# A change to a kernel

A Trainium2 kernel in Tile. Each change is traced through the code before it is run; then its result is given, and at the end why.

## The inputs

From the reference program:

~~~python
D_MODEL = 1024
BATCH = 1
SEQ = 256
DEPTH = 1
CONV_CH = 512
CONV_WIDTH = 31
N_HEADS = 8
N_KV_HEADS = 2
HEAD_DIM = 64
WINDOW = 128
ATTN_BLOCK = 128
N_GROUPS = 4
EXPERTS_PER_GROUP = 8
N_EXPERTS = N_GROUPS * EXPERTS_PER_GROUP
EXPERT_TOP_K = 2
D_FF_EXPERT = 512
MOE_BLOCK = 128
NORM_EPS = 1e-6
Q_DIM = N_HEADS * HEAD_DIM
KV_DIM = N_KV_HEADS * HEAD_DIM
IN_COLS = 2 * CONV_CH + Q_DIM + 2 * KV_DIM + 2 * D_MODEL
GRID_W = 64
CTX_LEN = 256
EPS = 1e-6
AXIS_ROPE_DIM = HEAD_DIM // 2
ROPE_THETA = 10000.0
Q_BLOCK = 128
HY_DIM = D_MODEL // 2
HY_ORDER = 2
HY_SHORT = 3
HY_EMB_BANDS = 16
HY_EMB_DIM = 1 + 2 * HY_EMB_BANDS
HY_FFN = 64
HY_FAST_DECAY = 0.3
HY_SLOW_DECAY = 1.5
HY_TARGET = 1e-2
Q_DIM_2 = N_HEADS * HEAD_DIM
KV_DIM_2 = N_KV_HEADS * HEAD_DIM
HY_COLS = (HY_ORDER + 1) * HY_DIM
GATE_COLS = 2 * D_MODEL
IN_COLS_2 = Q_DIM_2 + 2 * KV_DIM_2 + HY_COLS + GATE_COLS
PEER_HEADS = 8
PEER_N_KEYS = 128
PEER_N_EXPERTS = PEER_N_KEYS * PEER_N_KEYS
PEER_DK = 256
def setup_inputs(seed=0):
    out = dict(first_inputs(seed))
    for name, value in second_inputs(seed + 1).items():
        if name != "x":
            out[name + "_2"] = value
    return out
def setup_inputs(seed=0):
    import zlib
    import numpy as np
    out = dict(_drawn_inputs(seed))
    spreads = {}
    factors = {'g_mix': 2.696,
     'ln_conv_b': 3.033,
     'sinks': 3.08,
     'b_group': 4.952,
     'b_expert': 3.096,
     'norm_mix_g_2': 5.067,
     'norm_ffn_g_2': 23.96,
     'q_norm_g_2': 23.706,
     'k_norm_g_2': 27.862,
     'hy_conv_b_2': 4.854,
     'hf_b1_2': 5.451,
     'hf_b2_2': 5.047,
     'hf_b3_2': 3.728,
     'hf_freq_2': 8.0,
     'final_norm_g_2': 7.849,
     'b_dw': 3.029,
     'ln_conv_g': 4.182}
    for name, (base, spread) in spreads.items():
        noise = np.random.default_rng([zlib.crc32(name.encode()), seed]).standard_normal(out[name].shape)
        drawn = base * np.exp(spread * noise) if base else spread * noise
        out[name] = __import__('jax').numpy.asarray(drawn.astype(out[name].dtype))
    for name, factor in factors.items():
        out[name] = (out[name] * factor).astype(out[name].dtype)
    return out
~~~

## The kernel

This version passes the check below. Parts that the changes do not touch are left out, as marked.

~~~python
import math
from contextlib import ExitStack
import numpy as np
import concourse.bass as bass
import concourse.tile as tile
from concourse import mybir
F32 = mybir.dt.float32
F32R = mybir.dt.float32r
BF = mybir.dt.bfloat16
I32 = mybir.dt.int32
U32 = mybir.dt.uint32
AF = mybir.ActivationFunctionType
# ... lines 13 to 16 left out
D = 1024
# ... lines 18 to 30 left out
_RV = {"sinks": (0, 8), "rb": (8, 36), "qg": (44, 64), "kg": (108, 64)}
NRV = 172
class K:
    NF = 2
    HQ = (0, 2, 3, 3)
    FA = (3, 5, 7)
    F4 = (1, 4, 7, 10, 13)
    def __init__(self, tc, A, out, dbg=None):
        self.tc, self.nc, self.A, self.out, self.dbg = tc, tc.nc, A, out, dbg or {}
        self.n = 0
    def T(self, pool, shape, dt=F32, tag=None, bufs=None):
        self.n += 1
        nm = f"{tag or 't'}_{self.n}"
        kw = {"bufs": bufs} if bufs else {}
# ... lines 45 to 71 stand in the diff
            hi, lo = o
        else:
            hi = self.T(self.hp, shp, F32R, "hi")
            lo = self.T(self.hp, shp, F32R, "lo")
        ins = self.nc.scalar.activation(hi, w, AF.Copy)
        self.last_split = self.nc.vector.tensor_tensor(lo, w, hi.bitcast(F32), op=OP.subtract)
        if self.holds:
            h = self.holds.pop(0)
            if h:
                self.after(ins, h[0])
                self.after(self.last_split, h[1])
        return hi, lo
    def after(self, ins, prev):
        self.tc.add_manual_dep(ins.ins, prev.ins.name, mybir.DependencyInfo(
            mybir.DependencyClass.NoSync, mybir.DependencyReason.DATA), reason="issue order")
    def behind(self, ins, n=12):
        for q in reversed(self.nc.cur_bb.bb.instructions):
            if q is not ins.ins and q.engine == ins.ins.engine:
# ... lines 90 to 94 left out
    def split(self, pool, src, tag, bufs=None):
        shp = list(src.shape)
        hi = self.T(pool, shp, F32R, tag + "h", bufs)
        lo = self.T(pool, shp, F32R, tag + "l", bufs)
        self.nc.scalar.activation(hi, src, AF.Copy)
        self.nc.vector.tensor_tensor(lo, src, hi.bitcast(F32), op=OP.subtract)
        return hi, lo
# ... lines 102 to 109 left out
    def rsqrt(self, pool, src, scale, shape, eps=EPS, tag=None):
        nc = self.nc
        v = self.T(pool, shape, F32, (tag or "rsq") + "v", 2)
        y = self.T(pool, shape, F32, (tag or "rsq") + "y", 2)
        nc.vector.tensor_scalar(v, src, scale, eps, op0=OP.mult, op1=OP.add)
        m = self.mhalf
        n = 1
        for s in shape[1:]:
            n *= s
        m = m[:, :n]
        if len(shape) == 3:
            m = m.rearrange("p (a b) -> p a b", a=shape[1])
# ... lines 122 to 131 left out
            nc.vector.scalar_tensor_tensor(scr, x, 1.0, x, op0=OP.mult, op1=OP.mult, accum_out=ss)
        else:
            self.last_sq = nc.scalar.activation(scr, x, AF.Square, accum_out=ss)
        if c == 0:
            nc.vector.tensor_scalar(e, ss, 1.0 / D, EPS, op0=OP.mult, op1=OP.add)
        else:
            nc.vector.tensor_scalar(v, ss, 1.0 / D, e, op0=OP.mult, op1=OP.add)
            nc.gpsimd.tensor_tensor(y, v, self.mhalf[:, 0:1], op=OP.pow)
        return self.rq[4]
    def cv(self, name, i=0, n=1):
        o, w = _CV[name]
        return self.cvt[:, o + i:o + i + n]
    def build(self):
        tc, nc, A = self.tc, self.nc, self.A
# ... lines 146 to 152 stand in the diff
            er = es.enter_context(ExitStack())
            self.rpool = lambda n: er.enter_context(tc.tile_pool(name=n, bufs=1, side="right"))
            self.wi = 0
            self.pace = self.wrap = self.pe_hold = None
            self.holds = []
            def pool(st, name, bufs=1):
                return st.enter_context(tc.tile_pool(name=name, bufs=bufs, reuse_waits="tile"))
            with ExitStack() as e1:
# ... lines 161 to 168 stand in the diff
                self.cvt = self.T(l1, [128, NCV], F32, "cv")
                nc.sync.dma_start(self.cvt, A["cvec"])
                self.ident = self.T(keep, [128, 128], F32, "ident")
                nc.scalar.dma_start(self.ident, A["ident"])
                self.mhalf = self.T(keep, [128, 32], F32, "mhalf")
                nc.vector.memset(self.mhalf, -0.5)
                nc.scalar.activation(self.T(keep, [128, 1], F32, "warm"), self.mhalf[:, 0:1], AF.Tanh)
                self.iota = self.T(keep, [128, 128], F32, "iota")
                nc.scalar.dma_start(self.iota, A["iota"].to_broadcast([128, 128]))
                self.rev4 = self.T(keep, [128, 4], F32, "rev4")
                nc.vector.tensor_scalar(self.rev4, self.iota[:, 0:4], -1.0, 4.0, op0=OP.mult, op1=OP.add)
                tri = self.T(l1, [128, 128], F32, "tri")
                nc.scalar.dma_start(tri, A["tri"])
                self.trib, self.oneb = self.T(l1, [128, 128], BF, "trib"), self.T(l1, [128, 128], BF, "oneb")
                self.tri = tri
                self.rv = self.T(l1, [128, NRV], F32, "rv")
                nc.scalar.dma_start(self.rv, A["rvec"].to_broadcast([128, NRV]))
                with ExitStack() as e2:
                    self.m1 = pool(e2, "m1")
                    self.adag = self.ada()
                    self.mix1()
                    self.ada_end()
                with ExitStack() as e2:
# ... lines 192 to 200 stand in the diff
                    self.open_bp = late
                    self.moe()
                ew.close()
# ... lines 204 to 210 stand in the diff
            with ExitStack() as e1:
                self.pb = pool(e1, "pb")
                self.rt = pool(e1, "rt")
                self.gp = pool(e1, "gp", 3)
                self.peer()
    def xT(self, pool, x3, rstd, sc, bi, tag, xr=None, f=None, both=False, x32=None, early=(0,), behind=None):
        nc = self.nc
        fpool = f or pool
        xr = x3 if xr is x3 else self.T(xr or pool, [128, 2, D], F32, "xxr")
        for t in range(2):
            iv = nc.vector.tensor_scalar(xr[:, t, :], x3[:, t, :], rstd[:, t:t + 1], None, op0=OP.mult)
            if behind:
                self.after(iv, behind)
        ia = self.last_sq
        if both:
            hl = self.T(pool, [128, 8, 2, S], F32R, tag)
            hi, lo = hl[:, :, 0], hl[:, :, 1]
        else:
            hi = self.T(pool, [128, 8, S], F32R, tag + "h")
            lo = self.T(pool, [128, 8, S], F32R, tag + "l")
        pv = [self.ps().rearrange("p (a t) -> p a t", a=2) for _ in range(4)]
# ... lines 232 to 238 left out
        holds = [(ia, iv) if e else None for e in early]
        pairs = []
        for k in range(8):
            a, p = k % 2, pv[k % 4][:, k // 4, :]
            if bi:
                if a == 0:
                    f = self.T(fpool, [128, 2, S], F32, "xf", 2)
                i0, ia = ia, nc.scalar.activation(hi[:, k, :], p, AF.Identity, scale=sc(k), bias=bi(k))
# ... lines 247 to 253 left out
                if a:
                    iv = nc.vector.tensor_tensor(lo[:, k - 1:k + 1, :], f, hi[:, k - 1:k + 1, :].bitcast(F32),
                                                 op=OP.subtract)
            else:
                ia = nc.scalar.activation(hi[:, k, :], p, AF.Copy, scale=sc(k))
                iv = nc.vector.scalar_tensor_tensor(lo[:, k, :], p, sc(k), hi[:, k, :].bitcast(F32),
# ... lines 260 to 263 left out
        if x32 is not None:
# ... lines 265 to 267 left out
        return hl if both else (hi, lo)
    def col_group(self, srcs, xh, xl):
        w = [self.wsplit(self.wload(src, [8, 128])) for src in srcs]
        p = [self.ps()[:, :S] for _ in srcs]
# ... lines 272 to 275 left out
    def col_tile4(self, src, x):
        w = self.wload(src, [8, 128])
# ... lines 278 to 284 left out
    def col_tile(self, src, xh, xl, nk=8):
        w = self.wload(src, [nk, 128])
# ... lines 287 to 298 left out
    def ada_late(self):
        if self.late:
            self.ada_part(*self.late)
        self.late = None
    def ada(self):
        nc, A, keep, l1 = self.nc, self.A, self.keep, self.l1
# ... lines 305 to 313 left out
        for b in range(4):
            w = []
            for u in range(4):
                w.append(self.wload(A["ada"][4 * b + u].rearrange("p (k c) -> p k c", k=2), [2, 512]))
# ... lines 318 to 330 left out
            self.late = b, sx
# ... lines 332 to 348 left out
    def ada_vec(self, lo, hi, n, parts=(), i0=0):
        nc, m = self.nc, self.modT
        nc.vector.tensor_tensor(m[:, lo:hi, 0:n], m[:, lo:hi, 0:n],
                                self.cv("ada_b", lo, hi - lo)[:, :, None].to_broadcast([128, hi - lo, n]), op=OP.add)
# ... lines 353 to 355 left out
    def ada_row(self):
# ... lines 357 to 359 left out
        th = self.T(self.hp, [128, D], F32, "lo")
        nc.scalar.activation(th, self.scb, AF.Tanh, scale=0.5)
        nc.vector.scalar_tensor_tensor(self.scb, th, 1.0, self.scb, op0=OP.add, op1=OP.mult)
    def ada2(self):
        nc, m = self.nc, self.modT
        for s in range(32):
            w = self.wload(self.A["adat"][s], [1024])
# ... lines 367 to 382 left out
    def mix1(self):
        nc, m1, A = self.nc, self.m1, self.A
        ws = A["ws1"]
        wi = [0]
        def nxt():
            wi[0] += 1
            return ws[wi[0] - 1]
        self.ada_on, self.ada_n, self.ada_to, self.late = False, 0, 16, None
# ... lines 391 to 393 left out
        xh, xl = self.xT(m1, self.h, rstd, lambda k: self.cv("g_mix", k), None, "x", x32=x32, early=(1,))
# ... lines 395 to 417 left out
        def pace():
            for _ in range(6):
# ... lines 420 to 439 left out
        w = self.wload(nxt().rearrange("p (k c) -> p k c", k=8), [8, 128])
# ... lines 441 to 450 left out
        for j in range(16):
            src = nxt().rearrange("p (k c) -> p k c", k=8)
            p = self.col_tile4(src, x32) if j in self.F4 else self.col_tile(src, xh, xl)
# ... lines 454 to 456 left out
        for g in (cg, self.ag):
            for _ in g:
# ... lines 459 to 463 left out
        for jj in range(4):
            for _ in range(4):
                self.ada_step()
            wa = self.wsplit(self.wload(nxt(), [1024]))
            next(lg, 0)
            for a in range(2):
                self.merge_a(2 * jj + a, wa, a, attnh, attnl, th[:, 8 + 2 * jj + a, :])
                next(lg, 0)
        for _ in lg:
            pass
        for jj in range(4):
            wc = self.wsplit(self.wload(nxt(), [1024]))
            self.ada_step()
            for a in range(2):
                j = 2 * jj + a
# ... lines 479 to 505 left out
    def tokmajor_out(self, nxt, mh, ml, fin, more):
        def part(w, kk, t, p):
            wh, wl = w
            s = slice(t * 128, (t + 1) * 128)
            for a in range(2):
                k = 2 * kk + a
                self.mm3(p[t], mh[:, k, s], ml[:, k, s], wh[:, a, :], wl[:, a, :], k == 0, k == 7)
        for c in range(2):
            p = [self.ps(), self.ps()]
            ws = []
            for kk in range(4):
                ws.append(self.wsplit(self.wload(nxt().rearrange("p (k c) -> p k c", k=2), [2, 512]),
                                      more() if kk == 3 else None))
                if kk < 2:
                    for t in range(2):
                        part(ws[kk], kk, t, p)
            for t in range(2):
                for kk in (2, 3):
                    part(ws[kk], kk, t, p)
# ... lines 525 to 570 left out
    def attn1(self, qT, kT, v):
        nc, m1, A = self.nc, self.m1, self.A
# ... lines 573 to 577 left out
        for n in range(2):
            k0 = 128 * (1 - n)
            nk = S - k0
            kt = nk // 128
            sc = self.T(m1, [128, 8, S], F32, "xxr")
            for jj in range(2):
                pp = [self.ps().rearrange("p (a k) -> p a k", a=2) for _ in range(2)]
                for a in range(2):
                    j = 2 * jj + a
# ... lines 587 to 590 left out
                for s in range(2):
                    h = 4 * s + 2 * jj
# ... lines 593 to 623 left out
            for c in range(kt):
# ... lines 625 to 633 left out
            for c in range(kt):
                for s in range(2):
                    nc.tensor.matmul(po[s * 64:(s + 1) * 64, :], v[:, c, s * 64:(s + 1) * 64],
                                     pT[:, c, 4 * s:4 * s + 4, :], start=c == 0, stop=c == kt - 1)
# ... lines 638 to 642 left out
    def moe(self):
        nc, me, A = self.nc, self.me, self.A
        h = self.h
        rstd = self.rh
        wr = self.wload(A["wr"], [8, 36])
        xT = self.T(me, [128, 8, S], F32, "XT", 2)
        pl = [self.ps(), self.ps()]
        pv = [self.ps().rearrange("p (a t) -> p a t", a=2) for _ in range(4)]
# ... lines 651 to 674 left out
        def v(shape, dt=F32):
            return self.T(me, [128] + shape, dt)
# ... lines 677 to 700 left out
        w2, w1 = v([2, 2]), v([2])
# ... lines 702 to 705 left out
        tt(w2[:, :, 0], gs, pg, op=OP.mult)
        tt(w2[:, :, 1], w2[:, :, 0], w1, op=OP.mult)
# ... lines 708 to 711 left out
        tt(W, M, w2[:, :, 0:1].to_broadcast([128, 2, 32]), op=OP.mult)
        W2 = v([2, 32])
        tt(W2, M2, w2[:, :, 1:2].to_broadcast([128, 2, 32]), op=OP.mult)
# ... lines 715 to 723 left out
        nc.tensor.matmul(pr[:, 64:96], oneb, Mb[:, 0, :], start=True, stop=False)
        nc.tensor.matmul(pr[:, 64:96], oneb, Mb[:, 1, :], start=False, stop=True)
        R = v([2, 32])
        nc.vector.scalar_tensor_tensor(R, pr[:, 0:64].rearrange("p (t e) -> p t e", t=2), 1.0, M,
                                       op0=OP.add, op1=OP.mult)
        ts(R, R, -1.0, None, op0=OP.add)
        cnt, cmax, cmi = v([32]), v([1]), v([1], I32)
        nc.vector.tensor_copy(cnt, pr[:, 64:96])
        nc.vector.tensor_reduce(cmax, cnt, axis=AX.X, op=OP.max)
        nc.vector.tensor_copy(cmi, cmax)
        self.R, self.W, self.cnt, self.cmi, self.xnh, self.xnl = R, W, cnt, cmi, xh, xl
        many = nc.values_load(cmi[0:1, 0:1], min_val=0, max_val=S)
        wg = A["w_gate"].rearrange("e (p k) f -> e p k f", p=128)
# ... lines 737 to 743 stand in the diff
            bb = nc.cur_bb
            traced = len(bb.bb.instructions)
            cur = nxt = cur or group(lo)
            sws, mid, pend, y = [], None, None, None
            for e in range(lo, hi + 1):
                if e < hi:
                    if e % 4 == 0 and e > lo:
# ... lines 751 to 757 stand in the diff
                    mid = self.expert_mid(st)
                    if pend:
                        self.combine(*pend)
                        pend = None
                    if e % 2 == 0:
                        sws.append(self.selw(cur[1], e % 4))
                    if e % 4 == 2 and e + 2 < 32:
                        nxt = group(e + 2)
                    back(e, True)
                if e > lo and e % 2 == 0:
                    if pend:
                        self.combine(*pend)
                    pend = y, sws.pop(0)
            self.combine(*pend)
            q = [i for i in bb.bb.instructions[traced:] if i.engine == mybir.EngineType.PE]
            for i, j in zip(q, q[1:]):
                self.tc.add_manual_dep(j, i.name, mybir.DependencyInfo(
                    mybir.DependencyClass.NoSync, mybir.DependencyReason.DATA), reason="issue order")
            return nxt
        bg, steps, fresh = None, 0, False
        def back(e, again=False):
            nonlocal bg, steps, fresh
            if self.wrap or steps * 3 >= (e + 1) * 4 or again and fresh:
                return
            if not bg:
                self.open_bp()
                bg = self.background()
# ... lines 785 to 802 stand in the diff
        nc.vector.tensor_tensor(self.gf2, self.gf, self.gf, op=OP.mult)
        experts(28, 32, pre, cur)
    def overflow(self, many, wg, wu, wd):
        nc, me = self.nc, self.me
        tt, ts, stt = nc.vector.tensor_tensor, nc.vector.tensor_scalar, nc.vector.scalar_tensor_tensor
        with self.tc.If(many > 64):
            cnt, iota = self.cnt, self.iota
            ov = self.T(self.hp, [128, 32, 32], F32, "hi")
            x, c0, c1, ex, oh, pr, bk = [ov[:, i, :] for i in range(7)]
            ts(x, cnt, 64.0, None, op0=OP.is_gt)
            for lim in (128.0, 192.0):
                stt(x, cnt, lim, x, op0=OP.is_gt, op1=OP.add)
            nc.vector.tensor_copy(c0, x)
# ... lines 816 to 820 left out
            for j in range(7):
# ... lines 822 to 830 left out
                ts(s8[:, 2:3], s8[:, 2:3], 1000.0, -1000.0, op0=OP.mult, op1=OP.add)
                tt(s8[:, 2:3], s8[:, 2:3], s8[:, 1:2], op=OP.subtract)
                rj, wj = [ov[:, 7 + j, 8 + 2 * i:10 + 2 * i][:, :, None] for i in range(2)]
                for t in range(2):
                    tt(pr, oh, self.R[:, t, :], op=OP.mult)
                    nc.vector.tensor_reduce(rj[:, t, :], pr, axis=AX.X, op=OP.add)
                    tt(pr, oh, self.W[:, t, :], op=OP.mult)
                    nc.vector.tensor_reduce(wj[:, t, :], pr, axis=AX.X, op=OP.add)
                ts(rj, rj, s8[:, 2:3], None, op0=OP.add)
                ei = ov[:, 7 + j, 16:17].bitcast(I32)
                nc.vector.tensor_copy(ei, s8[:, 0:1])
                e = nc.values_load(ei[0:1, 0:1], engines=[mybir.EngineType.SP], min_val=0, max_val=31)
                t = self.T(self.hp, [128, D], F32, "lo")
# ... lines 844 to 853 stand in the diff
        tt = nc.vector.tensor_tensor
        n = R4.shape[2]
        sh = [128, 2, n, 64]
        if own:
            sg, sw = [x.rearrange("p (t e s) -> p t e s", t=2, e=n) for x in own[:2]]
            XT = own[2].rearrange("p (k s) -> p k s", k=8)
        else:
            sg = self.T(me, [128, 2, 4, 64], F32R, "selg", 2)[:, :, 0:n, :]
            sw = self.T(me, [128, 2, 4, 64], F32, "selw", 2)[:, :, 0:n, :]
            XT = self.T(me, [128, 8, 256], F32, "XT", 2)[:, :, 0:64 * n]
        tt(sg, self.iota[:, None, None, 0:64].to_broadcast(sh), R4[:, :, :, None].to_broadcast(sh), op=OP.is_equal)
        tt(sw, sg.bitcast(F32), W4[:, :, :, None].to_broadcast(sh), op=OP.mult)
        for k2 in range(4):
# ... lines 867 to 874 left out
            for a in range(2):
                k = 2 * k2 + a
                self.last_act = nc.scalar.activation(XT[:, k, :], p[:, a, :], AF.Copy, scale=self.cv("g_ffn", k))
        return XT, sw
    def selw(self, sw, i, n=2):
        nc, me = self.nc, self.me
        s2 = self.T(me, [128, 2, 2, 64], F32, "sel2", 2)
        for a in range(2):
            nc.vector.tensor_copy(s2[:, :, a, :], sw[:, :, i + (1 - a if n == 2 else 0), :])
        p = self.ps().rearrange("p (o t) -> p o t", o=2)
        for o in range(2):
            for t in range(2):
                src = sw[:, t, i:i + 2, :] if o == 0 and n == 2 else s2[:, t]
                nc.tensor.transpose(p[:, o, t * 128:(t + 1) * 128], src.rearrange("p a s -> p (a s)"), self.ident)
        o = self.T(me, [128, 2, S], F32R, "selwT", 2)
        nc.vector.tensor_scalar(o, p, 0.0, None, op0=OP.not_equal)
# ... lines 891 to 907 stand in the diff
        return ex
    def expert_mid(self, ex):
        nc, me = self.nc, self.me
        p = self.ps().rearrange("p (j s) -> p j s", j=4)
        for j in range(4):
            nc.tensor.transpose(p[:, j, :], ex[:, j::4], self.ident)
        th = self.T(me, [128, 4, 64], F32, "eth")
        nc.scalar.activation(th, p[:, :, 0:64], AF.Tanh, scale=0.5)
        nc.vector.scalar_tensor_tensor(th, th, 1.0, p[:, :, 0:64], op0=OP.add, op1=OP.mult)
        m = self.T(me, [128, 4, 64], F32, "em", 2)
        nc.vector.scalar_tensor_tensor(m, th, 0.5, p[:, :, 64:128], op0=OP.mult, op1=OP.mult)
        return m
# ... lines 920 to 927 stand in the diff
        if y is None:
            y = [self.T(me, [128, 2, 512], F32R, "ey" + n) for n in "hl"]
        for s in range(2):
            r = slice(64 * (s ^ odd), 64 * (s ^ odd) + 64)
            w = sw[1][r, s:s + 1]
            nc.scalar.activation(y[0][r, s, :], p[r, :], AF.Copy, scale=w)
            nc.vector.scalar_tensor_tensor(y[1][r, s, :], p[r, :], w, y[0][r, s, :].bitcast(F32),
                                           op0=OP.mult, op1=OP.subtract)
        return y
    def combine(self, y, sw, n=2):
        nc = self.nc
        for t in range(2):
            for s in range(2):
                r = slice(0, 128) if n == 2 else slice(64 * s, 64 * s + 64)
                p = self.ps()
                for i in range(2):
                    nc.tensor.matmul(p, sw[0][r, s, t * 128:(t + 1) * 128], y[i][r, s, :], start=i == 0, stop=i == 1)
                hh = self.h[:, t, s * 512:(s + 1) * 512]
                nc.vector.tensor_tensor(hh, hh, p, op=OP.add)
    def background(self):
        nc, A, l1, hp = self.nc, self.A, self.l2, self.hp
        bp = self.bp
        tt, ts, stt = nc.vector.tensor_tensor, nc.vector.tensor_scalar, nc.vector.scalar_tensor_tensor
        kv = self.T(l1, [128, 2, 512], F32, "kv")
        self.kT2, self.v2 = kv[:, 0], kv[:, 1].rearrange("p (t c) -> p t c", t=4)
        cx, ss = [], self.T(bp, [128, 2], F32, "css")
        for t in range(2):
            c = self.T(hp, [128, D], F32, "hi")
            nc.scalar.dma_start(c, A["ctx"][t * 128:(t + 1) * 128, :])
            sq = self.T(hp, [128, D], F32, "lo")
# ... lines 958 to 966 left out
        for k2 in range(4):
            if k2 % 2 == 0:
                hc.append(self.T(hp, [128, 4, S], F32, "lo"))
# ... lines 970 to 980 left out
        for i in range(2):
            w = self.T(hp, [128, 8, 128], F32, "hi")
# ... lines 983 to 1012 left out
        for i in range(3):
# ... lines 1014 to 1018 left out
            ts(n, a, 1.0 / (2 * math.pi), 12582912.0, op0=OP.mult, op1=OP.add)
            ts(n, n, -12582912.0, None, op0=OP.add)
            stt(a, n, -6.28125, a, op0=OP.mult, op1=OP.add)
            stt(a, n, -(2 * math.pi - 6.28125), a, op0=OP.mult, op1=OP.add)
# ... lines 1023 to 1035 left out
        kfc = self.T(l1, [128, 2, 512], F32, "kfc")
        for o in range(2):
            rsk = self.T(hp, [128, 2, 512], F32, "lo")
# ... lines 1039 to 1042 left out
            w4 = self.T(hp, [64, 2, 512], F32, "hi")
            nc.scalar.dma_start(w4, A["hfw4"][:, 1024 * o:1024 * o + 1024].rearrange("p (a c) -> p a c", a=2))
            for dr in range(2):
                f = self.T(hp, [128, 2, 512], F32, "hi")
                for t in range(2):
                    p = self.ps()
                    nc.tensor.matmul(p, cur[:, t * 128:(t + 1) * 128], w4[:, dr, :], start=True, stop=True)
# ... lines 1050 to 1064 left out
            sm = self.T(hp, [128, 2, 512], F32, "lo")
            df = self.T(hp, [128, 2, 512], F32, "lo")
# ... lines 1067 to 1070 left out
            kf = [kf[i // 2][:, i % 2, :] if i < 4 else kfc[:, o] for i in range(5)]
            for i in range(5):
                src = df if i in (2, 3) else sm
                p = self.ps()
                for t in range(2):
                    nc.tensor.matmul(p, FK[:, t, i * 128:(i + 1) * 128], src[:, t, :], start=t == 0, stop=t == 1)
# ... lines 1077 to 1081 left out
    def mix2(self):
        nc, m2, A, h = self.nc, self.m2, self.A, self.h
        tt, ts, stt = nc.vector.tensor_tensor, nc.vector.tensor_scalar, nc.vector.scalar_tensor_tensor
        ws = A["ws2"]
        wi = [0]
        def nxt():
            wi[0] += 1
            return ws[wi[0] - 1]
# ... lines 1090 to 1094 left out
        for t in range(2):
            o = slice(t, t + 1)
            scr = self.T(self.hp, [128, D], F32, "lo")
# ... lines 1098 to 1107 left out
        xh, xl = self.xT(m2o, h, rs, lambda k: self.ma[:, 0, k:k + 1], lambda k: self.modT[:, k, 0:1], "x", early=(1,))
# ... lines 1109 to 1119 left out
        for u in range(4):
            wh, wl = self.wsplit(self.wload(nxt().rearrange("p (k c) -> p k c", k=2), [2, 512]))
# ... lines 1122 to 1129 left out
        for u in range(2):
            wh, wl = self.wsplit(self.wload(nxt().rearrange("p (k c) -> p k c", k=4), [4, 256]))
# ... lines 1132 to 1160 left out
        late = []
        for i in range(12):
            p = self.col_tile(nxt().rearrange("p (k c) -> p k c", k=8), xh, xl)
            if len(late) > 1 or late and i > 7:
                turn(*late.pop(0))
# ... lines 1166 to 1170 left out
            if i < 8:
                late.append((i, z))
# ... lines 1173 to 1185 left out
        for _ in ag:
# ... lines 1187 to 1189 left out
        for jj in range(4):
            wa = self.wsplit(self.wload(nxt(), [1024]))
            self.ada_step()
            for a in range(2):
                next(hg, 0)
                self.merge_a(2 * jj + a, wa, a, ah, al, th[:, 2 * jj + a, :])
        for _ in hg:
            pass
        hh, hl = self.hy
        for jj in range(4):
            wh = self.wsplit(self.wload(nxt(), [1024]))
            self.ada_step()
            for a in range(2):
                j = 2 * jj + a
                self.merge_b(j, wh, a, hh, hl, th[:, 8 + j, :], th[:, j, :], mh, ml, m2)
# ... lines 1205 to 1211 stand in the diff
            sl = slice(c * 512, (c + 1) * 512)
            o = self.T(self.m2o, [128, 512], F32, "xf", 2)
            stt(o, p, 0.5, self.g1[:, sl], op0=OP.mult, op1=OP.mult)
            self.last_x2 = tt(self.x2[:, t, sl], h[:, t, sl], o, op=OP.add)
            self.rs2 = self.rms_part(self.l1, self.x2, t, c, "rx")
        def more():
            x = self.T(self.m2o, [128, 2, 2, 512], F32R, "xxr")
            return x[:, 0], x[:, 1]
        self.tokmajor_out(nxt, mh, ml, fin, more)
    def attn2(self, qk, rope):
        nc, m2 = self.nc, self.m2
        tt, ts, stt = nc.vector.tensor_tensor, nc.vector.tensor_scalar, nc.vector.scalar_tensor_tensor
        ah = self.T(m2, [128, 4, S], F32R, "ah")
# ... lines 1225 to 1251 left out
        for _ in range(4):
            yield
        qT = self.T(m2, [128, 4, S], F32, "qT")
        for jj in range(2):
            p = self.ps().rearrange("p (a t) -> p a t", a=2)
            for a in range(2):
                for t in range(2):
                    nc.tensor.transpose(p[:, a, t * 128:(t + 1) * 128],
                                        qk[:, t, (2 * jj + a) * 128:(2 * jj + a) * 128 + 128], self.ident)
            nc.scalar.activation(qT[:, 2 * jj:2 * jj + 2, :], p, AF.Copy)
# ... lines 1262 to 1313 left out
    def hyena(self, vt, x1t, x2T, FT, IV):
        nc, m2 = self.nc, self.m2
        tt = nc.vector.tensor_tensor
        src = vt
        for o in range(2):
            kf = self.kf[o]
            Y = self.T(self.m2o, [128, 4, 512], F32, "xxr")
            for i in range(2):
                U = []
                for f in (i, 2 + i):
                    p = self.ps()
                    for t in range(2):
                        nc.tensor.matmul(p, FT[:, t, f * 128:(f + 1) * 128], src[:, t, :], start=t == 0, stop=t == 1)
# ... lines 1327 to 1338 left out
            if o == 0:
# ... lines 1340 to 1346 left out
                src = y1
# ... lines 1348 to 1360 left out
    NB = [16, 8, 8, 4, 4, 2, 2, 2] + [1] * 8
# ... lines 1362 to 1368 left out
    def peer_in(self):
        px = self.px
        self.xm = self.xT(px, self.x2, self.rs2, lambda k: self.ma[:, 2, k:k + 1], lambda k: self.modT[:, 24 + k, 0:1],
                          "xm", xr=self.m2o, f=self.m2o, both=True, early=(0, 0, 1), behind=self.last_x2)
        self.x2d = self.T(self.dp, [S, D], F32, "x2d")
        self.nc.sync.dma_start(self.x2d.rearrange("(t p) d -> p t d", p=128), self.x2)
    def peer(self):
        nc, A = self.nc, self.A
        tt, ts, stt = nc.vector.tensor_tensor, nc.vector.tensor_scalar, nc.vector.scalar_tensor_tensor
        xm = self.xm
# ... lines 1379 to 1382 left out
        kt = []
        self.iotb = self.T(self.rt, [128, 640], BF, "iotb")
        nc.vector.tensor_copy(self.iotb[:, 0:128], self.iota)
        nc.vector.tensor_copy(self.iotb[:, 128:640].rearrange("p (e a) -> p e a", a=4),
                              self.iota[:, :, None].to_broadcast([128, 128, 4]))
        Sc = Bf[:, 128 * ND - 4096:].rearrange("p (m t n) -> p m t n", m=16, t=2)
        rg = self.routing([Bf[:, 128 * ND - 8192 + 2048 * t:128 * ND - 6144 + 2048 * t] for t in range(2)], Sc)
        late = None
        def score(m, q, kt):
            p = self.ps()[:, :S]
            for t in range(2):
                nc.tensor.matmul(p[:, t * 128:(t + 1) * 128], q[:, t * 128:(t + 1) * 128], kt, start=True, stop=True)
            nc.scalar.activation(Sc[:, m], p.rearrange("p (t n) -> p t n", t=2), AF.Copy)
        first = dict(enumerate(self.col_group([A["wq"][m].rearrange("p (k c) -> p k c", k=8) for m in range(self.NF)],
                                              xh, xl)))
        x32 = self.T(self.px, [128, 8, S], F32, "x32")
# ... lines 1399 to 1406 stand in the diff
                p = self.col_tile(A["wq"][m].rearrange("p (k c) -> p k c", k=8), xh, xl)
            q = self.T(self.rt, [128, S], F32, "qp", 2)
# ... lines 1409 to 1415 stand in the diff
        for _ in range(3):
# ... lines 1417 to 1425 stand in the diff
        def act(c, tau, p):
            if tau < ND:
                nc.scalar.activation(B[:, c, tau:], p[:, tau:], AF.Gelu_apprx_tanh)
            if tau:
                g = self.T(self.rt, [128, ND], F32, "qp", 2)
                nc.scalar.activation(g[:, :tau], p[:, :tau], AF.Gelu_apprx_tanh)
                tt(B[:, c, :tau], B[:, c, :tau], g[:, :tau], op=OP.mult)
        nj = self.NS * self.GJ
        def gathers(n):
            nonlocal ga
            if ga is None:
                if not self.picked:
                    return
# ... lines 1439 to 1444 left out
        for c in range(128):
            if c < self.C0:
                for _ in range(2 if c < 12 else 1):
                    next(rg, 0)
            else:
                if c == self.C0:
                    for _ in rg:
# ... lines 1452 to 1458 left out
            w = self.wload(A["ut"][c].rearrange("p (k e) -> p k e", k=8), [8, 128])
# ... lines 1460 to 1465 left out
        acc = [self.ps()[:, :S] for _ in range(8)]
        def prod(c, k, w):
            self.pace_pe = nc.tensor.matmul(acc[k][:, N0:], w[:, k * 128:(k + 1) * 128], B[:, c, :],
                                            start=c == 0, stop=c == 127)
# ... lines 1470 to 1473 left out
        for c in range(126):
            gathers(128 + c)
            w = self.wload(A["v"][c], [1024])
            for k in range(8):
                prod(c, k, w)
# ... lines 1479 to 1482 left out
        last = [(c, self.wload(A["v"][c], [1024])) for c in range(126, 128)]
        gn = self.wload(A["fnorm"].to_broadcast([128, D]), [1024])
# ... lines 1485 to 1499 left out
        for _ in ga:
            pass
        g2 = self.modT[:, 40:48, 0]
        sq = self.T(self.gp, [128, 2 * D], F32, "g")
        oT = self.T(self.gp, [128, 2 * D], F32, "g").rearrange("p (i k t) -> p i k t", i=2, k=4)
        oT = [oT[:, i] for i in range(2)]
        for k in range(8):
            o = oT[k // 4][:, k % 4]
            for w in last:
# ... lines 1509 to 1511 left out
                prod(w[0], k, w[1])
# ... lines 1513 to 1530 left out
    def expand(self, x32):
# ... lines 1532 to 1535 left out
        for s in range(self.NS):
            w = self.T(self.gp, [128, 2 * D], F32, "g")[:, 0:D].rearrange("p (k g t) -> p k g t", k=8, g=G)
            nc.gpsimd.tensor_copy(w, x32[:, :, None, s * n:(s + 1) * n].to_broadcast([128, 8, G, n]))
            for hf in range(2):
                p = self.ps()
                for kk in range(4):
                    nc.tensor.transpose(p[:, kk * 128:(kk + 1) * 128],
                                        w[:, 4 * hf + kk].rearrange("p g t -> p (g t)"), self.ident)
                nc.scalar.activation(self.gx[s][:, hf * 512:(hf + 1) * 512], p, AF.Copy)
    def picks(self, e0, e1, w):
        nc = self.nc
        n, J = self.GN, self.GJ
        t = self.T(self.gp, [128, 2 * D], F32, "g")
# ... lines 1549 to 1562 left out
    def gathered(self):
        nc, A = self.nc, self.A
# ... lines 1565 to 1567 left out
        def fetch(i):
            if i < n:
                buf[i] = self.T(self.gp, [128, 2 * D], F32, "g")
# ... lines 1571 to 1601 left out
    def routing(self, halves, Sc):
# ... lines 1603 to 1616 left out
        g = self.T(self.gp, [128, 2 * D], F32, "g")
# ... lines 1618 to 1637 left out
        for t in range(2):
# ... lines 1639 to 1645 left out
            half = halves[t].bitcast(BF).rearrange("p (h x) -> p h x", h=16)
# ... lines 1647 to 1670 left out
            st = [sum(self.NB[:i]) for i in range(9)]
            ts(fa, p, float(st[1]), None, op0=OP.is_ge)
            for i in range(2, 8):
                stt(fa, p, float(st[i]), fa, op0=OP.is_ge, op1=OP.add)
            yield
            ts(fb, p, float(st[8] - 1), 0.0, op0=OP.subtract, op1=OP.max)
            tt(bf["a"], fa, fb, op=OP.add)
            ts(fb, p, float(st[1]), float(self.NB[0] // self.NB[1]), op0=OP.is_ge, op1=OP.mult)
            for i in range(2, 9):
                stt(fb, p, float(st[i]), fb, op0=OP.is_ge, op1=OP.add)
# ... lines 1681 to 1685 left out
            ts(fb, p, float(st[8]), 0.0, op0=OP.subtract, op1=OP.max)
            tt(bf["b"], fc, fb, op=OP.subtract)
            yield
            for i, (rk, e) in enumerate((("a", "e0"), ("b", "e1"))):
                oh = half[:, 8 * i:8 * i + 8, :].rearrange("p h (j a) -> p h j a", j=16)
# ... lines 1691 to 1721 left out
    def gbuild(self, B):
# ... lines 1723 to 1728 left out
        l2 = self.T(self.rt, [128, 512], F32, "gl2")
        sh = [128, 2, 128, 4]
        def prep(i):
# ... lines 1732 to 1736 left out
            l = (l2 if i % 2 else gx[:, 1536:2048]).rearrange("p (a e) -> p a e", a=4)
# ... lines 1738 to 1759 left out
def _col(w, k):
    return w.reshape(k, 128, w.shape[1]).transpose(1, 0, 2).reshape(128, -1)
def _vec(v):
    return v.reshape(-1, 128).T
def _consts():
    t01 = np.linspace(0.0, 1.0, S, dtype=np.float32)[:, None]
    w = (np.float32(2.0 * math.pi) * np.arange(S, dtype=np.float32)[:, None] / np.float32(S)).astype(np.float32)
# ... lines 1767 to 1769 left out
    lo, hi = math.log(1e-2) / 1.5, math.log(1e-2) / 0.3
    deltas = np.abs(np.linspace(lo, hi, 512, dtype=np.float32))
# ... lines 1772 to 1786 left out
    def rows(a):
        return _f(a.reshape(-1, 128, a.shape[1]).transpose(1, 0, 2))
    return _f(z.T), rows(F), rows(FK), rows(iv), rows(dec)
def rows_k(w, k):
    return [_col(w[o:o + 128 * k], k) for o in range(0, w.shape[0], 128 * k)]
# ... lines 1792 to 1801 left out
def _prep(I):
# ... lines 1803 to 1805 left out
    tiles = []
# ... lines 1807 to 1816 left out
    for w in (wa, wc):
        for jj in range(4):
            tiles.append(_col(w[:, jj * 256:(jj + 1) * 256], 4))
    def rows(w):
        return [_col(w[kk * 256:(kk + 1) * 256, c * 512:(c + 1) * 512], 2) for c in range(2) for kk in range(4)]
# ... lines 1822 to 1824 left out
    def put(name, a):
        o, n = _CV[name]
        assert a.shape[1] == n, (name, a.shape)
        cv[:a.shape[0], o:o + n] = a
# ... lines 1829 to 1845 left out
    P["ada"] = _f(np.stack([_col(I["ada_w_2"][0][kk * 256:(kk + 1) * 256, b * 512:(b + 1) * 512], 2)
                            for b in range(4) for kk in range(4)]))
# ... lines 1848 to 1855 left out
    w2 = I["w_in_2"][0]
    P["wkv2"] = _f(np.stack([_col(w2[:, 512:640], 8), _col(w2[:, 640:768], 8)]))
# ... lines 1858 to 1870 left out
    P["keysT"] = _f(np.stack([I["peer_keys1_2"][0], I["peer_keys2_2"][0]], 1).transpose(3, 0, 1, 2).reshape(128, 2048))
# ... lines 1872 to 1878 left out
    q2 = w2[:, 0:512].reshape(D, 2, 4, 64).transpose(0, 2, 1, 3).reshape(D, 512)
    tiles = rows_k(q2, 2) + rows_k(w2[:, 512:768], 4)
    for o in range(768, 4352, 128):
        tiles.append(_col(w2[:, o:o + 128], 8))
    wa, wh = I["w_attn_out_2"][0], I["w_hy_out_2"][0]
    wa = wa.reshape(2, 4, 64, D).transpose(1, 0, 2, 3).reshape(512, D)
    for w in (wa, wh):
        for jj in range(4):
            tiles.append(_col(w[:, jj * 256:(jj + 1) * 256], 4))
# ... lines 1888 to 1897 left out
def kernel(**inputs):
# ... lines 1899 to 1902 left out
    args = {n: nc.dram_tensor(f"in_{n}_dram", list(a.shape), mybir.dt.from_np(a.dtype), kind="ExternalInput").ap()
# ... lines 1904 to 1909 left out
~~~

## The check

Each version is built for the chip and then run in the instruction-level simulator with its race detector on. The run must end, and the outputs must be finite and agree with the reference within bounds. A version can fail by a data race, a semaphore race, a deadlock, NaN or inf, wrong values, a read of memory that it has not written, or a refusal by the build. The simulator fills memory that was never written with NaN and refuses most reads of bytes that still belong to an earlier tile. Tile gives a tile its slot at its first write; tiles of one tag take their slots in the order in which the code first writes them, while other ready work may be reordered; a deadlock over slots is found when the kernel is built.

## Change 1, to the kernel above

~~~diff
--- before.py
+++ after.py
@@ -45,27 +45,40 @@
         return pool.tile(list(shape), dt, name=nm, tag=tag or nm, **kw)
     def ps(self, dt=F32):
         return self.T(self.pp, [128, 512], dt, "ps")
-    def wload(self, src, shape, eng=None):
+    def pools(self, *groups):
+        self.wpools = [g[:2] + g[3:] for g in groups for _ in range(g[2])]
+        self.wi, self.half = 0, None
+    def wnext(self):
         pools = self.wpools
-        p, tag = pools[self.wi % len(pools)]
+        e = pools[self.wi % len(pools)]
         self.wi += 1
-        if p is None:
-            v = tag[:, :math.prod(shape)]
-            if len(shape) == 2:
-                v = v.rearrange("p (a b) -> p a b", a=shape[0])
-            (eng or self.nc.sync).dma_start(v, src)
-            return v
         if self.wrap and self.wi == len(pools):
             self.wpools, self.wrap, self.wi = self.wrap, None, 0
-        t = self.T(p, [128, 1024], F32, tag)
-        n = 1
-        for s in shape:
-            n *= s
+        return e
+    def wload(self, src, shape, eng=None):
+        n = math.prod(shape)
+        if self.half is None:
+            p, tag, m = self.wnext()
+            if p is None:
+                t = tag
+            else:
+                t = self.T(p, [128, 1024 * m], F32, tag)
+            if m > 1:
+                self.half = t[:, 1024:]
+        else:
+            t, self.half = self.half, None
         v = t[:, :n]
         if len(shape) == 2:
             v = v.rearrange("p (a b) -> p a b", a=shape[0])
         (eng or self.nc.sync).dma_start(v, src)
         return v
+    def wload2(self, src, shape):
+        if self.half is None and self.wpools[self.wi % len(self.wpools)][2] > 1:
+            p, tag, m = self.wnext()
+            t = self.T(p, [128, 2048], F32, tag).rearrange("p (i a b) -> p i a b", i=2, a=shape[0])
+            self.nc.sync.dma_start(t.rearrange("p i a b -> p (i a) b"), src(0, 2))
+            return [t[:, i] for i in range(2)]
+        return [self.wload(src(i, 1), shape) for i in range(2)]
     def wsplit(self, w, o=None):
         shp = list(w.shape)
         if o:
@@ -146,7 +159,7 @@
         with ExitStack() as es:
             keep = es.enter_context(tc.tile_pool(name="keep", bufs=1))
             self.keep = keep
-            self.wA = es.enter_context(tc.tile_pool(name="wA", bufs=4))
+            self.wA = es.enter_context(tc.tile_pool(name="wA", bufs=2))
             self.hp = es.enter_context(tc.tile_pool(name="hp", bufs=3))
             self.pp = es.enter_context(tc.tile_pool(name="pp", bufs=8, space=PSUM))
             self.dp = es.enter_context(tc.tile_pool(name="dp", bufs=1, space=DRAM))
@@ -161,8 +174,7 @@
                 self.l1 = l1 = pool(e1, "l1")
                 self.l2 = pool(e1, "l2")
                 ew = ExitStack()
-                wB = pool(ew, "wB", 7)
-                self.wpools = [(self.wA, "wA")] * 4 + [(wB, "wB")] * 7
+                self.pools((self.wA, "wA", 2, 2), (pool(ew, "wB", 3), "wB", 3, 2))
                 self.h = self.T(l1, [128, 2, D], F32, "h")
                 for t in range(2):
                     nc.sync.dma_start(self.h[:, t, :], A["x"][t * 128:(t + 1) * 128, :])
@@ -192,9 +204,11 @@
                     self.me = pool(e2, "me")
                     self.wE = ExitStack()
                     r = self.wi % len(self.wpools)
-                    self.wpools = self.wpools[r:] + self.wpools[:r] + [(pool(e2, "wC", 3), "wC")] * 3
-                    self.early = [(self.l2, n) for n in ("kv", "kfc", "kfa0", "kfb0", "kfa1", "kfb1")]
-                    self.early += [(pool(self.wE, "wE", 4), "wE")] * 4 + [(self.hp, "hi")] * 3 + [(self.hp, "lo")] * 3
+                    self.wpools = self.wpools[r:] + self.wpools[:r] + [(pool(e2, "wC", 2), "wC", 2)] * 2
+                    self.half = None
+                    self.early = [(self.l2, n, 1) for n in ("kv", "kfc", "kfa0", "kfb0", "kfa1", "kfb1")]
+                    self.early += [(pool(self.wE, "wE", 2), "wE", 2)] * 2
+                    self.early += [(self.hp, "hi", 1)] * 3 + [(self.hp, "lo", 1)] * 3
                     def late():
                         self.wE.close()
                         self.bp = pool(e2, "bp")
@@ -204,7 +218,7 @@
                 with ExitStack() as e2:
                     self.m2o = pool(e2, "m2o")
                     self.m2e = ExitStack()
-                    self.wpools = [(self.wA, "wA")] * 4 + [(pool(self.m2e, "wD", 3), "wD")] * 3
+                    self.pools((self.wA, "wA", 2, 2), (pool(self.m2e, "wD", 3), "wD", 3, 1))
                     self.m2 = pool(self.m2e, "m2")
                     self.mix2()
                     self.peer_in()
@@ -737,7 +751,7 @@
         wu = A["w_up"].rearrange("e (p k) f -> e p k f", p=128)
         wd = A["w_down"].rearrange("e (p j) d -> e p j d", p=128)
         def gu(e):
-            return [lambda kq, w=w: w[e][:, 2 * kq:2 * kq + 2, :] for w in (wg, wu)]
+            return [lambda q, n, w=w: w[e][:, 2 * q:2 * (q + n), :] for w in (wg, wu)]
         def experts(lo, hi, pre=None, cur=None):
             def group(e):
                 return self.gather(R[:, :, e:e + 4], W[:, :, e:e + 4])
@@ -751,7 +765,7 @@
                         cur = nxt
                     st = self.expert_up(*gu(e), cur[0][:, :, (e % 4) * 64:(e % 4) * 64 + 64], pre if e == lo else None)
                 if e > lo:
-                    y = self.expert_down(mid, lambda j: wd[e - 1][:, j, :], (e - 1) % 2, sws[0],
+                    y = self.expert_down(mid, lambda j, n: wd[e - 1][:, j:j + n, :], (e - 1) % 2, sws[0],
                                          y if e % 2 == 0 else None)
                 if e < hi:
                     back(e)
@@ -785,18 +799,18 @@
             fresh = next(bg, True)
             steps += 1
         pools = self.wpools
-        self.wi = 0
+        self.wi, self.half = 0, None
         self.wpools = pools + self.early
         self.wrap = pools
         cur = experts(0, 28)
         for _ in bg:
             pass
         pools = self.wpools
-        self.wi = 0
-        pre = [self.up_load(*gu(28), kq) for kq in range(4)]
-        self.wpools = pools[-3:]
+        self.wi, self.half = 0, None
+        pre = [self.up_load(*gu(28), kk) for kk in range(2)]
+        self.wpools = pools[-2:]
         self.overflow(many, wg, wu, wd)
-        self.wpools, self.wi = pools, 8
+        self.wpools, self.wi, self.half = pools, 4, None
         self.gf = self.T(self.hp, [128, D], F32, "hi")
         nc.sync.dma_start(self.gf, A["gfin"].to_broadcast([128, D]))
         self.gf2 = self.T(self.hp, [128, D], F32, "hi")
@@ -844,10 +858,10 @@
                 XT, sw = self.gather(rj, wj, [self.T(self.hp, [128, 128], F32R, "lo"), t[:, 0:128], t[:, 512:D]])
                 def part(w, a, n):
                     return w[bass.ds(e, 1), :, a:a + n, :].rearrange("a p k f -> p (a k) f")
-                st = self.expert_up(lambda kq: part(wg, 2 * kq, 2), lambda kq: part(wu, 2 * kq, 2), XT)
+                st = self.expert_up(lambda q, n: part(wg, 2 * q, 2 * n), lambda q, n: part(wu, 2 * q, 2 * n), XT)
                 m = self.expert_mid(st)
                 sw = self.selw(sw, 0, 1)
-                y = self.expert_down(m, lambda i: part(wd, i, 1).rearrange("p k f -> p (k f)"), 0, sw)
+                y = self.expert_down(m, lambda j, n: part(wd, j, n), 0, sw)
                 self.combine(y, sw, 1)
     def gather(self, R4, W4, own=None):
         nc, me = self.nc, self.me
@@ -891,17 +905,17 @@
         w = self.T(me, [128, 2], F32, "slotw", 3)
         nc.vector.tensor_reduce(w, p, axis=AX.X, op=OP.add)
         return o, w
-    def up_load(self, g, u, kq):
-        return [self.wload(f(kq), [2, 512]) for f in (g, u)]
+    def up_load(self, g, u, kk):
+        return [self.wload2(lambda i, n: f(2 * kk + i, n), [2, 512]) for f in (g, u)]
     def expert_up(self, g, u, XT, pre=None):
         nc, me = self.nc, self.me
         p = self.ps()
-        for kq in range(4):
-            w = pre[kq] if pre else self.up_load(g, u, kq)
-            for a in range(2):
-                k = 2 * kq + a
+        for kk in range(2):
+            w = pre[kk] if pre else self.up_load(g, u, kk)
+            for a in range(4):
+                k = 4 * kk + a
                 for s in range(2):
-                    nc.tensor.matmul(p[64 * s:64 * s + 64, :], XT[:, k, :], w[s][:, a, :],
+                    nc.tensor.matmul(p[64 * s:64 * s + 64, :], XT[:, k, :], w[s][a // 2][:, a % 2, :],
                                      start=k == 0, stop=k == 7)
         ex = self.T(me, [128, 512], F32, "ex", 2)
         nc.scalar.activation(ex, p, AF.Copy)
@@ -920,8 +934,9 @@
     def expert_down(self, m, d, odd, sw, y=None):
         nc, me = self.nc, self.me
         p = self.ps()
+        w2 = [self.wload2(lambda i, n: d(2 * jj + i, n), [1, 1024]) for jj in range(2)]
         for j in range(4):
-            w = self.wload(d(j), [1024])
+            w = w2[j // 2][j % 2][:, 0, :]
             for s in (odd, 1 - odd):
                 r = 64 * (s ^ odd)
                 nc.tensor.matmul(p[r:r + 64, :], m[:, j, :], w[:, 512 * s:512 * s + 512], start=j == 0, stop=j == 3)
@@ -1205,7 +1220,7 @@
         while self.ada_n < self.ada_to:
             self.ada_step()
         self.m2e.close()
-        self.wpools = [(self.wA, "wA")]
+        self.pools((self.wA, "wA", 1, 2))
         self.px = self.rpool("px")
         self.x2 = self.T(self.px, [128, 2, D], F32, "x2")
         def fin(t, c, p):
@@ -1399,8 +1414,9 @@
         for m in range(16):
             if m > 2:
                 next(rg, 0)
-            if m % 8 == 0:
-                kt = self.wload(A["keysT"][:, m * 128:(m + 8) * 128].rearrange("p (m n) -> p m n", m=8), [8, 128])
+            if m == 0:
+                kt = self.T(self.gp, [128, 2 * D], F32, "g").rearrange("p (m n) -> p m n", m=16)
+                nc.sync.dma_start(kt, A["keysT"].rearrange("p (m n) -> p m n", m=16))
             if m in first:
                 p = first[m]
             else:
@@ -1409,7 +1425,7 @@
             nc.scalar.activation(q, p, AF.Copy)
             if late:
                 score(*late)
-            late = (m, q, kt[:, m % 8, :])
+            late = (m, q, kt[:, m, :])
             if m == 4:
                 tt(x32, xh.bitcast(F32), xl.bitcast(F32), op=OP.add)
         score(*late)
@@ -1417,9 +1433,8 @@
             next(rg)
         self.expand(x32)
         w4 = self.T(self.px, [128, 4, 1024], F32, "xm")
-        self.wpools = [(self.wA, "wA")] * 4 + [(self.hp, "hi")] * 3 + [(self.hp, "lo")] * 3
-        self.wpools += [(None, w4[:, i, :]) for i in range(4)]
-        self.wi = 0
+        self.pools((self.wA, "wA", 2, 2), (self.hp, "hi", 3, 1), (self.hp, "lo", 3, 1))
+        self.wpools += [(None, w4[:, i, :], 1) for i in range(4)]
         gb = ga = self.pace_pe = None
         tau = 0
         self.sums = []
~~~

### Trace

1. Hunks in order.
- `pools`, `wnext`, `wload`, `wload2`: entries become (pool, tag, m); an m=2 tile is [128, 2048] F32 and serves two loads through `self.half`.
- `wA` bufs 4 to 2, `wB` 7 to 3, `wC` 3 to 2, `wE` 4 to 2, all with m=2.
- `mix2` rotation: `wA` twice, `wD` three times with m=1.
- `gu`, `wd` and `overflow` lambdas take a start and a count.
- `moe`: `pre` has two entries, `pools[-2:]`, `wi` restarts at 4.
- `up_load`, `expert_up`, `expert_down`: loads in pairs.
- Before `tokmajor_out` of `mix2`: a single `wA` entry.
- `peer`: `kt` becomes one "g" tile of `gp` (bufs 3); final rotation rebuilt.

2. `pools`. For `(self.wA, "wA", 2, 2)`, `g[:2] + g[3:]` is (wA, "wA", 2), repeated `g[2]` = 2 times. The appended `(None, w4[:, i, :], 1)` unpacks to three values, and `t = tag` gives the view. Every entry has three fields.

3. `wload`. Call one takes a tile, stores `t[:, 1024:]`, and writes `t[:, :n]`; call two writes the stored half. Each `v` is written by its own `dma_start` before any caller reads it. A dropped half (`self.half = None`) is returned to nobody, so its unwritten bytes are not read. In the rotation line, `r = self.wi % 5` indexes five entries.

4. Space per partition. `wA`: 4×4 = 16 KiB before, 2×8 = 16 after. `wB`: 28 to 24. `wC`: 12 to 16. `wE`: 16 to 16. `wD` stays at 12. `wB` plus `wC` is 40 KiB in both versions, so the `moe` peak does not grow. `kt` uses an existing "g" shape of 8 KiB.

5. `expert_up` indices. `wg[e]` is [128, 8, 512]. `up_load(kk)` passes `f(2*kk + i, n)`. Paired path, kk=0: `src(0, 2)` is rows 0:4; kk=1: q=2, rows 4:8. The destination `p (i a) b` is [128, 4, 512]. The read `w[s][a // 2][:, a % 2, :]` is row a of the four, so k = 4kk + a matches: kk=1, a=3 gives row 7 with `stop=k == 7`. Fallback path: `src(i, 1)` is rows 2(2kk+i) to +2, shape [128, 2, 512], the same mapping. The matmul order over k and s, with `start=k == 0` on partitions 0:64 and 64:128, is the old sequence; the Trainium skill, page "PSUM — Partial Sum Buffer", states that groups in different quadrants of a bank are independent.

6. `expert_down`. Shape [1, 1024]: the tile is [128, 2, 1, 1024], `src(0, 2)` is `wd[e-1][:, 2jj:2jj+2, :]`. `w2[j // 2][j % 2][:, 0, :]` is row j for j = 0 to 3. The lambda closes over `jj` but is called inside `wload2` at once. The fallback source is [128, 1, 1024] against `v` of [128, 1, 1024]. In `overflow`, `part(wd, j, n)` gives [128, n, 1024] and `part(wg, 2q, 2n)` rows 4kk to 4kk+4. All are F32 to F32 copies on `nc.sync`.

7. Do the larger live sets exhaust a tag? One `up_load` now holds up to four m=1 tiles before its first matmul. Rotation: 7 entries of m=2 (indices 0-6), six `l2` tags (7-12), `wE` (13-14), "hi" (15-17), "lo" (18-20). Order from `wi` = 0: up(0) takes 0-3; up(1) kk=0 takes 4, 5; kk=1 takes 6, then 7, 8; down(0) takes 9, 10 and 11, 12; up(2) kk=0 takes 13, 14; kk=1 takes 15, 16, 17, 18; down(1) takes 19, 20, which wraps, then entry 0. The worst case is three "hi" tiles in three slots, and the "lo" tile 18 has readers that need only tiles 15-18. No pair splits across a half, so `self.half` stays None. `back` returns while `self.wrap` is set; the first call after the wrap runs `late`, closing `wE` after up(2) has been traced.

8. Steady state over 7 entries: four tiles for up, two for down, each read by matmuls traced before the rotation returns to that tag's slot. At most two tiles are loaded ahead of their readers, and every tag has at least two slots.

9. `pre` and `overflow`. With `self.wrap` None, `pools` is the 7 entries, the last two `wC`. `pre` takes entries 0-3, all `wA` or `wB`, live across the `If`. Inside, `pools[-2:]` alternates over two `wC` slots: g and u of kk=0 fill both, their matmuls read nothing from kk=1, so the slots come free; the two down tiles fill both likewise. Afterwards `wi` = 4: `experts(28, 32)` runs up(28) on `pre` first, then up(29) takes 4, 5, 6, 0. Entry 0's slot is released by up(28), earlier on TensorE.

10. `tokmajor_out` with `wA` alone. Eight loads make four tiles in two slots. c=0: kk 0, 1 in tile A, kk 2, 3 in tile B. c=1 needs A back, whose only readers are the `wsplit` copy and subtract of kk 0 and 1. B's second split writes into `more()` on "xxr", which needs no `wA` slot. The chain has no cycle. `peer` continues at `wi` = 8 with `half` None; `col_group` loads NF = 2 halves of one tile.

11. `ada` loads four weights per b, now two or three tiles. `late = b, sx` defers work on `sx`; lines 318-330 are left out. Holding four loads costs at most three of five tiles.

12. `kt`. `keysT` is [128, 2048]; the single DMA writes all 16×128 columns before `score` reads `kt[:, m, :]`, m = 0 to 15, last at `score(*late)` for m=15. Does "g" run out? `routing` is a generator, so its `g` is traced at the first `next(rg, 0)`, m=3, after `kt`: two of three slots. `expand` takes its first "g" after the last `score`, and each `w` is consumed by transposes. If routing's `g` stays live, two slots still rotate. Lines 1379-1382 and the rest of `routing` are left out; the printed lines show one "g" tile there.

13. Final rotation: 12 entries giving 14 loads. `last` (two loads) and `gn` are three consecutive loads, on at most three distinct tiles or views, each tag with enough slots. A `w4` view is rewritten once per rotation on one tile, ordered by Tile's access tracking against its earlier matmul readers.

14. Weighing. Indices agree on both load paths, space does not grow, and no printed sequence demands more slots than a tag has. The remaining exposure is a slot deadlock: `kt` holding a "g" slot through sixteen trips, and the two-slot `wC` rotation inside the `If`. The riskiest new access is the `kt` tile; it is closed by `score(*late)` preceding `self.expand(x32)`, which frees the slot before further "g" tiles are needed. The version is expected to pass, with deadlock the likeliest alternative.

Verdict before the run: it passes the check (chance of passing: 72 in 100).

### Result

The version passed the check. It also gave the right result on a Trainium2 chip.

## Why change 1 passed

A near version deadlocked:

~~~text
DeadlockException: Deadlock detected!
Tile xm_1711_9217 (needed by I-9491, InstDMACopy from kernel.py::73) is waiting for a slot of tag 'xm' of pool 'px' (bufs=1); all of that tag's slots are held by xm_1593_8386.
Tile g_1708_9203 (needed by I-9204, InstTensorCopy from kernel.py::1552) is waiting for a slot of tag 'g' of pool 'gp' (bufs=3); all of that tag's slots are held by g_1623_8558, g_1702_9175, g_1705_9189.
Tile wA_1654_8806 (needed by I-8807, InstDMACopy from kernel.py::73) is waiting for a slot of tag 'wA' of pool 'wA' (bufs=2); all of that tag's slots are held by wA_1613_8511, wA_1648_8758.
[cut]
~~~

From that version to this one:

~~~diff
--- before.py
+++ after.py
@@ -1415,6 +1415,7 @@
             if m > 2:
                 next(rg, 0)
-            if m % 8 == 0:
-                kt = self.wload(A["keysT"][:, m * 128:(m + 8) * 128].rearrange("p (m n) -> p m n", m=8), [8, 128])
+            if m == 0:
+                kt = self.T(self.gp, [128, 2 * D], F32, "g").rearrange("p (m n) -> p m n", m=16)
+                nc.sync.dma_start(kt, A["keysT"].rearrange("p (m n) -> p m n", m=16))
             if m in first:
                 p = first[m]
@@ -1425,5 +1426,5 @@
             if late:
                 score(*late)
-            late = (m, q, kt[:, m % 8, :])
+            late = (m, q, kt[:, m, :])
             if m == 4:
                 tt(x32, xh.bitcast(F32), xl.bitcast(F32), op=OP.add)
~~~

The weak place was the key tile `kt` in `peer`. After `self.pools((self.wA, "wA", 1, 2))` the rotation is one tag with two slots, each slot carrying two loads.

In the near version `kt` came from `wload`. `col_group` took tile 1 (`wq[0]`, `wq[1]`). At m=0 `kt` took the first half of tile 2 and `wq[2]` the second, so tile 2 stayed held until `score` for m=7, traced in trip m=8. The other slot carried (3,4), (5,6), then `wq[7]` with the second `kt`, held until `score` for m=15. `wq[8]` needs a third slot. It is traced before `score(*late)` for m=7, and the later scores that free the other slot need `wq[8]` and beyond.

The message matches: a `wA` tile needed by the `InstDMACopy` waits while both slots are held, likely by the two `kt` tiles. The waits on "xm" and "g" likely follow, since `w4` and `expand` come after the loop. That `score` first writes a "ps" tile which the code takes after the one for `wq[8]`, if `col_tile` takes its sum from `self.ps()` as `col_group` does (its lines are left out); tiles of one tag are first written in code order, so the `score` cannot go ahead.

The rule comes from the code and the message: a slot returns only after every reader of either half. The passing version loads `kt` into one "g" tile of `gp`, so `wA` holds only `wq` pairs read at once. The original kernel had four single-load slots.

The trace in hindsight. One number is false: step 10 has `peer` continue at `wi` = 8, but `wnext` counts once per tile, so the eight loads of `tokmajor_out` leave `wi` at 4. With a single entry in the rotation this changes nothing. Step 12 decided it: `kt` in "g" holds one of three slots and is released by the last `score(*late)` before `self.expand(x32)`. The trace tested the new home of `kt` but never said what the move prevents; step 10 stopped at `col_group` and did not run the m loop over the two `wA` slots. Steps 11 and 12 rested on left-out lines of `ada` and `routing`, and step 9 assumed tiles held across the `If` are harmless. The build, which the pass includes, settles those doubts and the two-slot `wC` rotation, since a deadlock over slots is found there. The trace named no second fault.

To carry over. When loads are packed two to a tile and `bufs` is halved, list each long-lived load in the rotation and run the loop by hand: a tile stays held until the last reader of either half, so two such loads can pin both slots.
